# A change to a kernel

A Trainium2 kernel in Tile. Each change is traced through the code before it is run; then its result is given, and at the end why.

## The inputs

From the reference program:

~~~python
D_MODEL = 1024
BATCH = 1
SEQ = 512
DEPTH = 1
RET_HEADS = 4
RET_HEAD_DIM = 128
RET_WIDTH = RET_HEADS * RET_HEAD_DIM
RET_CHUNK = 128
RET_ROPE_BASE = 10000.0
ATT_HEADS = 8
ATT_HEAD_DIM = 64
ATT_WIDTH = ATT_HEADS * ATT_HEAD_DIM
ATT_ROT_DIM = ATT_HEAD_DIM // 4
ATT_ROPE_BASE = 500000.0
MOBA_BLOCK = 256
MOBA_TOPK = 3
QUERY_BLOCK = 128
MIX_WIDTH = RET_WIDTH + ATT_WIDTH
IN_WIDTH = 4 * RET_WIDTH + 3 * ATT_WIDTH
FFN_DIM = 2816
NORM_EPS = 1e-6
kernel_name = "hybrid_retention_moba_macaron"
_drawn_inputs = setup_inputs
def setup_inputs(seed: int = 0) -> dict:
    key = jax.random.key(seed)
    ks = jax.random.split(key, 16)
    L = DEPTH
    def w(k, shape, fan_in):
        return jax.random.normal(k, shape, jnp.float32) * fan_in ** -0.5
    def gain(k, shape):
        return 1.0 + 0.02 * jax.random.normal(k, shape, jnp.float32)
    return {
        "x": jax.random.normal(ks[0], (BATCH, SEQ, D_MODEL), jnp.float32),
        "ffn1_norm_w": gain(ks[1], (L, D_MODEL)),
        "ffn1_w_gate": w(ks[2], (L, D_MODEL, FFN_DIM), D_MODEL),
        "ffn1_w_up": w(ks[3], (L, D_MODEL, FFN_DIM), D_MODEL),
        "ffn1_w_down": w(ks[4], (L, FFN_DIM, D_MODEL), FFN_DIM),
        "mix_norm_w": gain(ks[5], (L, D_MODEL)),
        "w_in": w(ks[6], (L, D_MODEL, IN_WIDTH), D_MODEL),
        "ret_out_beta": gain(ks[7], (L, RET_WIDTH)),
        "q_norm_w": gain(ks[8], (L, ATT_HEAD_DIM)),
        "k_norm_w": gain(ks[9], (L, ATT_HEAD_DIM)),
        "att_out_beta": gain(ks[10], (L, ATT_WIDTH)),
        "w_out": w(ks[11], (L, MIX_WIDTH, D_MODEL), MIX_WIDTH),
        "ffn2_norm_w": gain(ks[12], (L, D_MODEL)),
        "ffn2_w_gate": w(ks[13], (L, D_MODEL, FFN_DIM), D_MODEL),
        "ffn2_w_up": w(ks[14], (L, D_MODEL, FFN_DIM), D_MODEL),
        "ffn2_w_down": w(ks[15], (L, FFN_DIM, D_MODEL), FFN_DIM),
    }
def setup_inputs(seed=0):
    import zlib
    import numpy as np
    out = dict(_drawn_inputs(seed))
    spreads = {}
    factors = {'ffn1_norm_w': 4.677,
     'ret_out_beta': 8.0,
     'q_norm_w': 5.873,
     'k_norm_w': 5.07,
     'att_out_beta': 4.955,
     'ffn2_norm_w': 8.0}
    for name, (base, spread) in spreads.items():
        noise = np.random.default_rng([zlib.crc32(name.encode()), seed]).standard_normal(out[name].shape)
        drawn = base * np.exp(spread * noise) if base else spread * noise
        out[name] = __import__('jax').numpy.asarray(drawn.astype(out[name].dtype))
    for name, factor in factors.items():
        out[name] = (out[name] * factor).astype(out[name].dtype)
    return out
~~~

## The kernel

This version passes the check below.

~~~python
from contextlib import ExitStack
import concourse.bass as bass
import concourse.tile as tile
from concourse import mybir
from concourse._compat import with_exitstack
F32 = mybir.dt.float32
F32R = mybir.dt.float32r
AF = mybir.ActivationFunctionType
OP = mybir.AluOpType
S = 512
D = 1024
KB = 8
F = 2816
FB = 22
RH, RD = 4, 128
AH, AD = 8, 64
EPS = 1e-6
NT = S // 128
@with_exitstack
def tile_layer(ctx: ExitStack, tc: tile.TileContext, x_t, cols_in, wg1, wu1, wd1, w_int, w_inn,
               w_o, wg2, wu2, wd2, ctab, rtab, atab, out):
    nc = tc.nc
    const = ctx.enter_context(tc.tile_pool(name="const", bufs=1))
    NS, NRAW, NSPLIT = 80, 3, 3
    sp = ctx.enter_context(tc.tile_pool(name="sp", bufs=NS))
    wp = ctx.enter_context(tc.tile_pool(name="wp", bufs=4))
    cp = ctx.enter_context(tc.tile_pool(name="cp", bufs=16))
    dp = ctx.enter_context(tc.tile_pool(name="dp", bufs=1, space=bass.MemoryType.DRAM))
    pp = ctx.enter_context(tc.tile_pool(name="pp", bufs=1, space=bass.MemoryType.PSUM))
    BANKS = {"p": 2, "s": 2, "t": 3, "o": 1}
    def slot(dt=F32, shape=(128, 512)):
        return sp.tile(list(shape), dt, name="s", tag="s")
    def bank(tag):
        return pp.tile([128, 512], F32, name=tag, tag=tag, bufs=BANKS[tag])
    def col(n):
        return cp.tile([128, n], F32, name="c", tag="c")
    def f32(ap):
        return ap.bitcast(F32)
    cols = const.tile([128, 34], F32, name="cols")
    nc.sync.dma_start(cols, cols_in)
    NW = [cols[:, 8 * i:8 * i + 8] for i in range(3)]
    BETA_R, BETA_A = cols[:, 24:28], cols[:, 28:32]
    QW, KW = cols[:, 32:33], cols[:, 33:34]
    ct = const.tile([128, 6, 128], F32, name="ct")
    IDENT, MASKT, ROT, HEADM, EVENM, ODDM = (ct[:, i, :] for i in range(6))
    ones_d = const.tile([128, 128], F32, name="ones_d")
    nc.vector.memset(ones_d, 1.0 / D)
    ones_r = const.tile([128, 128], F32, name="ones_r")
    nc.vector.memset(ones_r, 1.0 / RD)
    epsc = const.tile([128, 1], F32, name="epsc")
    nc.vector.memset(epsc, EPS)
    zeroc = const.tile([128, 1], F32, name="zeroc")
    nc.vector.memset(zeroc, 0.0)
    def split_w(src, shape):
        n = shape[1] * shape[2]
        raw = wp.tile([128, 1024], F32, name="raw", tag="raw", bufs=NRAW)
        h = wp.tile([128, 1024], F32R, name="wh", tag="wh", bufs=NSPLIT)
        lo = wp.tile([128, 1024], F32R, name="wl", tag="wl", bufs=NSPLIT)
        nc.sync.dma_start(raw[:, :n].rearrange("p (a b) -> p a b", a=shape[1]), src)
        nc.scalar.activation(h[:, :n], raw[:, :n], AF.Copy)
        nc.vector.tensor_sub(lo[:, :n], raw[:, :n], f32(h[:, :n]))
        r = lambda t: t[:, :n].rearrange("p (a b) -> p a b", a=shape[1])
        return r(h), r(lo)
    def mm3(ps, wh, wl, xh, xl, start, stop):
        nc.tensor.matmul(ps, wh, xh, start=start, stop=False)
        nc.tensor.matmul(ps, wh, xl, start=False, stop=False)
        nc.tensor.matmul(ps, wl, xh, start=False, stop=stop)
    def split(src, n=512, h=None, lo=None):
        h = slot(F32R) if h is None else h
        lo = slot(F32R) if lo is None else lo
        nc.scalar.activation(h[:, :n], src, AF.Copy)
        nc.vector.tensor_sub(lo[:, :n], src, f32(h[:, :n]))
        return h, lo
    tables = [None]
    def logs_and_exps():
        pre = nc.scalar.preload_act_table_set("natural_log_exp_and_others")
        tc.keep_in_program_order(pre)
        tables[0] = pre.ins
    def ln_exp(*args, **kwargs):
        with tc.issue_after(tables[0]):
            nc.scalar.activation(*args, **kwargs)
    def rsqrt(v):
        y, a = slot(), slot()
        ln_exp(y, v, AF.Ln)
        ln_exp(y, y, AF.Exp, scale=-0.5)
        nc.scalar.activation(a, y, AF.Square)
        nc.vector.scalar_tensor_tensor(a, a, -0.5, v, op0=OP.mult, op1=OP.mult)
        nc.vector.scalar_tensor_tensor(a, a, 1.5, y, op0=OP.add, op1=OP.mult)
        return a
    class Stream:
        def __init__(self, nw):
            self.nw, self.parts, self.ssq = nw, [], None
        def add(self, kb, x):
            w = self.nw[:, kb:kb + 1]
            h, lo = slot(F32R), slot(F32R)
            nc.scalar.activation(h, x, AF.Copy, scale=w)
            nc.vector.scalar_tensor_tensor(lo, x, w, f32(h), op0=OP.mult, op1=OP.subtract)
            self.parts.append((h, lo))
            sq = slot()
            nc.scalar.activation(sq, x, AF.Square)
            if self.ssq is None:
                self.ssq = sq
            else:
                nc.gpsimd.tensor_add(self.ssq, self.ssq, sq)
        def stats(self):
            ps = bank("o")
            nc.tensor.matmul(ps, ones_d, self.ssq, start=True, stop=True)
            v = slot()
            logs_and_exps()
            nc.vector.tensor_scalar(v, ps, EPS, None, op0=OP.add)
            self.v, self.r = v, rsqrt(v)
    def ffn(st, x, wg, wu, wd, nxt):
        hs = []
        for fb in range(FB):
            ps = []
            for w, tag in ((wg, "p"), (wu, "s")):
                wh, wl = split_w(w[fb], (128, 8, 128))
                p = bank(tag)
                for kb in range(KB):
                    xh, xl = st.parts[kb]
                    mm3(p, wh[:, kb], wl[:, kb], xh, xl, kb == 0, kb == KB - 1)
                ps.append(p)
            if fb == 0:
                st.stats()
            g, u = slot(), slot()
            nc.vector.tensor_mul(g, ps[0], st.r)
            nc.scalar.activation(g, g, AF.Silu)
            nc.vector.tensor_mul(u, ps[1], st.r)
            nc.vector.tensor_mul(g, g, u)
            hs.append(split(g))
        for db in range(KB):
            p = bank("ps"[db % 2])
            for f0 in range(0, FB, 8):
                n = min(8, FB - f0)
                wh, wl = split_w(wd[db, :, f0:f0 + n, :], (128, n, 128))
                for j in range(n):
                    fb = f0 + j
                    mm3(p, wh[:, j], wl[:, j], hs[fb][0], hs[fb][1], fb == 0, fb == FB - 1)
            y = slot()
            nc.vector.scalar_tensor_tensor(y, p, 0.5, x[db], op0=OP.mult, op1=OP.add)
            x[db] = y
            nxt(db, y)
    x = []
    s1 = Stream(NW[0])
    for kb in range(KB):
        t = slot()
        nc.sync.dma_start(t, x_t[kb])
        x.append(t)
        s1.add(kb, t)
    nc.sync.dma_start(ct, ctab)
    s2 = Stream(NW[1])
    ffn(s1, x, wg1, wu1, wd1, s2.add)
    saved = dp.tile([KB, 128, S], F32, name="saved")
    for kb in range(KB):
        nc.gpsimd.dma_start(saved[kb], x[kb])
    s2.stats()
    V, R = s2.v, s2.r
    pt = bank("o")
    for t in range(NT):
        nc.tensor.transpose(pt[:, t * 128:(t + 1) * 128], R[:, t * 128:(t + 1) * 128], IDENT)
    rc, rc2 = col(4), col(4)
    nc.vector.tensor_copy(rc, pt[:, ::128])
    nc.vector.tensor_mul(rc2, rc, rc)
    def proj(c):
        wh, wl = split_w(w_int[c], (128, 8, 128))
        p = bank("p")
        for kb in range(KB):
            xh, xl = s2.parts[kb]
            mm3(p, wh[:, kb], wl[:, kb], xh, xl, kb == 0, kb == KB - 1)
        return p
    gates = []
    for h in range(RH):
        p = proj(8 + h)
        g = slot()
        nc.vector.tensor_mul(g, p, R)
        nc.scalar.activation(g, g, AF.Silu)
        gates.append(g)
    logs_and_exps()
    def natural(c0):
        ps = [bank("t") for _ in range(3)] + [bank("o")]
        for c in range(4):
            wh, wl = split_w(w_inn[c0 + c], (128, 2, 512))
            for a in range(2):
                kb = 2 * c + a
                xh, xl = s2.parts[kb]
                for t in range(NT):
                    ts = slice(t * 128, (t + 1) * 128)
                    nc.tensor.matmul(ps[t], xh[:, ts], wh[:, a], start=kb == 0, stop=False)
                    nc.tensor.matmul(ps[t], xh[:, ts], wl[:, a], start=False, stop=False)
                    nc.tensor.matmul(ps[t], xl[:, ts], wh[:, a], start=False, stop=kb == KB - 1)
        return ps
    rv, va = [], []
    def ret_v():
        for t, p in enumerate(natural(4)):
            h, lo = slot(F32R), slot(F32R)
            nc.scalar.activation(h, p, AF.Copy, scale=rc2[:, t:t + 1])
            nc.vector.scalar_tensor_tensor(lo, p, rc2[:, t:t + 1], f32(h), op0=OP.mult, op1=OP.subtract)
            rv.append((h, lo))
    def att_v():
        for t, p in enumerate(natural(0)):
            va.append([])
            for half in range(2):
                h, lo = slot(F32R, (128, 2, 192)), slot(F32R, (128, 2, 192))
                nc.gpsimd.memset(f32(h[:, :, 64:128]), 0.0)
                nc.gpsimd.memset(f32(lo[:, :, 64:128]), 0.0)
                src = p[:, half * 256:half * 256 + 256].rearrange("p (a e d) -> p a e d", a=2, e=2)
                for e in range(2):
                    ho, l_o = h[:, :, 128 * e:128 * e + 64], lo[:, :, 128 * e:128 * e + 64]
                    nc.scalar.activation(ho, src[:, :, e, :], AF.Copy, scale=rc[:, t:t + 1])
                    nc.vector.scalar_tensor_tensor(l_o, src[:, :, e, :], rc[:, t:t + 1], f32(ho),
                                                   op0=OP.mult, op1=OP.subtract)
                va[t].append((h, lo))
    mix = [None] * 8
    def ret_qk(h):
        res = []
        for i in range(2):
            p = proj(4 * i + h)
            cs, sn = slot(), slot()
            nc.sync.dma_start(cs, rtab[h, i, 0])
            nc.sync.dma_start(sn, rtab[h, i, 1])
            sw = slot()
            nc.scalar.activation(sw[0:64], p[64:128], AF.Copy)
            nc.scalar.activation(sw[64:128], p[0:64], AF.Copy)
            nc.gpsimd.tensor_mul(sw, sw, sn)
            nc.vector.tensor_mul(cs, p, cs)
            nc.gpsimd.tensor_add(cs, cs, sw)
            res.append(split(cs))
        return res
    def ret_attend(h, qk):
        (qh, ql), (kh, kl) = qk
        sb = [bank("t") for _ in range(3)]
        place = [(0, 0), (1, 0), (2, 0), (1, 384)]
        ah = [slot(F32R) for _ in range(3)]
        al = [slot(F32R) for _ in range(3)]
        for j in range(NT):
            b, c = place[j]
            n = S - 128 * j
            js = slice(128 * j, 128 * j + 128)
            mm3(sb[b][:, c:c + n], kh[:, js], kl[:, js], qh[:, 128 * j:], ql[:, 128 * j:], True, True)
            ad = sp.tile([128, 128], F32, name="ad", tag="ad", bufs=2)
            nc.vector.tensor_mul(ad, sb[b][:, c:c + 128], MASKT)
            nc.vector.tensor_copy(ah[b][:, c:c + 128], ad)
            nc.vector.tensor_sub(al[b][:, c:c + 128], ad, f32(ah[b][:, c:c + 128]))
            if n > 128:
                o = slice(c + 128, c + n)
                nc.scalar.activation(ah[b][:, o], sb[b][:, o], AF.Copy)
                nc.vector.tensor_sub(al[b][:, o], sb[b][:, o], f32(ah[b][:, o]))
        po = bank("o")
        hs = slice(128 * h, 128 * h + 128)
        for j in range(NT):
            b, c = place[j]
            n = S - 128 * j
            vh, vl = rv[j]
            mm3(po[:, 128 * j:], vh[:, hs], vl[:, hs], ah[b][:, c:c + n], al[b][:, c:c + n],
                j == 0, j == NT - 1)
        sq, o = slot(), slot()
        nc.scalar.activation(sq, po, AF.Square)
        nc.scalar.activation(o, po, AF.Copy, scale=BETA_R[:, h:h + 1])
        pm = bank("s")
        nc.tensor.matmul(pm, ones_r, sq, start=True, stop=True)
        nc.gpsimd.tensor_mul(o, o, gates[h])
        nc.vector.scalar_tensor_tensor(sq, V, EPS, pm, op0=OP.mult, op1=OP.add)
        r = rsqrt(sq)
        nc.vector.tensor_mul(o, o, r)
        mix[h] = split(o)
    acs, asn, mask = slot(), slot(), slot()
    nc.sync.dma_start(acs, atab[0])
    nc.sync.dma_start(asn, atab[1])
    nc.sync.dma_start(mask, atab[2])
    def att_qk(pr):
        res = []
        for i, w in ((0, QW), (1, KW)):
            p = proj(12 + 4 * i + pr)
            sq, q = slot(), slot()
            nc.scalar.activation(sq, p, AF.Square)
            nc.scalar.activation(q, p, AF.Copy, scale=w)
            pm = bank("s")
            nc.tensor.matmul(pm, HEADM, sq, start=True, stop=True)
            pq = bank("s")
            nc.tensor.matmul(pq, ROT, q, start=True, stop=True)
            nc.vector.scalar_tensor_tensor(sq, V, EPS, pm, op0=OP.mult, op1=OP.add)
            r = rsqrt(sq)
            t = slot()
            nc.vector.tensor_mul(t, pq, asn)
            nc.gpsimd.tensor_mul(q, q, acs)
            nc.gpsimd.tensor_add(q, q, t)
            nc.vector.tensor_mul(q, q, r)
            res.append(split(q))
        return res
    def att_attend(pr, qk):
        (qh, ql), (kh, kl) = qk
        sums = col(8)
        po = bank("o")
        for half in range(2):
            nb = half + 1
            for e in range(2):
                ds = slice(64 * e, 64 * e + 64)
                pts = [bank("t") for _ in range(nb)]
                for ii in range(2):
                    i = 2 * half + ii
                    n = 128 * (i + 1)
                    ps = bank("s")
                    qs = slice(128 * i, 128 * i + 128)
                    mm3(ps[:, :n], qh[ds, qs], ql[ds, qs], kh[ds, :n], kl[ds, :n], True, True)
                    sm = slot()
                    mx, nm = col(1), col(1)
                    nc.vector.tensor_tensor_reduce(out=sm[:, :n], in0=ps[:, :n], in1=mask[:, S - n:],
                                                   scale=1.0, scalar=-1e30, op0=OP.add, op1=OP.max,
                                                   accum_out=mx)
                    nc.vector.tensor_scalar(nm, mx, -0.125, None, op0=OP.mult)
                    ln_exp(sm[:, :n], sm[:, :n], AF.Exp, scale=0.125, bias=nm,
                           accum_out=sums[:, 2 * i + e:2 * i + e + 1])
                    for j in range(i + 1):
                        b, c = divmod(j, 2)
                        o = 256 * c + 128 * (ii if j < 2 * half + 1 else 0)
                        nc.tensor.transpose(pts[b][:, o:o + 128], sm[:, 128 * j:128 * j + 128], IDENT)
                parts = []
                for b in range(nb):
                    n = 384 if b == nb - 1 else 512
                    h, lo = slot(F32R), slot(F32R)
                    nc.scalar.activation(h[:, :n], pts[b][:, :n], AF.Copy)
                    nc.vector.tensor_sub(lo[:, :n], pts[b][:, :n], f32(h[:, :n]))
                    parts.append((h, lo))
                vs = slice(64 * e, 64 * e + 128)
                for j in range(2 * nb):
                    b, c = divmod(j, 2)
                    n = 256 if j < 2 * half + 1 else 128
                    vh, vl = va[j][pr // 2]
                    h, lo = parts[b]
                    mm3(po[:, 256 * nb - n:256 * nb], vh[:, pr % 2, vs], vl[:, pr % 2, vs],
                        h[:, 256 * c:256 * c + n], lo[:, 256 * c:256 * c + n],
                        e == 0 and j == 0, e == 1 and j == 2 * nb - 1)
        sq, o = slot(), slot()
        nc.scalar.activation(sq, po, AF.Square)
        nc.scalar.activation(o, po, AF.Copy, scale=BETA_A[:, pr:pr + 1])
        pm = bank("s")
        nc.tensor.matmul(pm, HEADM, sq, start=True, stop=True)
        pl = bank("s")
        m = slot()
        nc.vector.tensor_copy(m.rearrange("p (a d) -> p a d", d=64),
                              sums.unsqueeze(2).to_broadcast([128, 8, 64]))
        for i in range(NT):
            qs = slice(128 * i, 128 * i + 128)
            nc.tensor.transpose(pl[:, qs], m[:, qs], IDENT)
        m = slot()
        nc.scalar.activation(m, pl, AF.Square)
        nc.vector.scalar_tensor_tensor(m, m, EPS, pm, op0=OP.mult, op1=OP.add)
        r = rsqrt(m)
        nc.vector.tensor_mul(o, o, r)
        mix[4 + pr] = split(o)
    qa = att_qk(0)
    att_v()
    qr = ret_qk(0)
    for u in range(4):
        att_attend(u, qa)
        if u == 0:
            ret_v()
        if u < 3:
            qa = att_qk(u + 1)
        ret_attend(u, qr)
        if u < 3:
            qr = ret_qk(u + 1)
    s3 = Stream(NW[2])
    order = [4, 0, 5, 1, 6, 2, 7, 3]
    for db in range(KB):
        t = slot()
        nc.gpsimd.dma_start(t, saved[db])
        wh, wl = split_w(w_o[db], (128, 8, 128))
        p = bank("p")
        for n, kb in enumerate(order):
            mm3(p, wh[:, kb], wl[:, kb], mix[kb][0], mix[kb][1], n == 0, n == KB - 1)
        y = slot()
        nc.vector.tensor_add(y, p, t)
        x[db] = y
        s3.add(db, y)
    ffn(s3, x, wg2, wu2, wd2, lambda db, y: nc.sync.dma_start(out[db], y))
def _tables(np):
    f32, f64 = np.float32, np.float64
    def angles(theta, rot):
        half = rot // 2
        inv = f32(theta) ** (-np.arange(half, dtype=f32) * f32(2.0) / f32(rot))
        return np.arange(S, dtype=f32)[None, :] * inv.astype(f32)[:, None]
    ident = np.eye(128, dtype=f32)
    j, i = np.meshgrid(np.arange(128), np.arange(128), indexing="ij")
    maskt = (i >= j).astype(f32)
    rot = np.zeros((128, 128), f32)
    for h in range(2):
        for d in range(8):
            rot[64 * h + 8 + d, 64 * h + d] = 1.0
            rot[64 * h + d, 64 * h + 8 + d] = 1.0
    headm = np.kron(np.eye(2), np.full((64, 64), 1.0 / AD)).astype(f32)
    evenm, oddm = np.zeros((128, 128), f32), np.zeros((128, 128), f32)
    evenm[:64, :64] = 1.0 / AD
    evenm[64, :64] = EPS
    oddm[64:, 64:] = 1.0 / AD
    oddm[0, 64:] = EPS
    ctab = np.stack([ident, maskt, rot, headm, evenm, oddm], axis=1)
    a = angles(10000.0, RD).astype(f64)
    cos, sin = np.concatenate([np.cos(a)] * 2), np.concatenate([-np.sin(a), np.sin(a)])
    t = np.arange(S, dtype=f64)
    rtab = np.zeros((RH, 2, 2, 128, S), f32)
    for h in range(RH):
        lg = np.log(1.0 - 2.0 ** (-5.0 - h))
        for n, g in enumerate((np.exp(lg * t), np.exp(-lg * t) * RD ** -0.5)):
            rtab[h, n, 0] = cos * g
            rtab[h, n, 1] = sin * g
    a = angles(500000.0, 16).astype(f64)
    acos, asin = np.ones((128, S), f64), np.zeros((128, S), f64)
    for h in range(2):
        acos[64 * h:64 * h + 16] = np.concatenate([np.cos(a)] * 2)
        asin[64 * h:64 * h + 16] = np.concatenate([-np.sin(a), np.sin(a)])
    mask = np.zeros((128, S), f32)
    mask[:, 384:] = np.where(j >= i, 0.0, -1e30)
    atab = np.stack([acos.astype(f32), asin.astype(f32), mask])
    return ctab, rtab, atab
def kernel(**inputs):
    import numpy as np
    import concourse.bacc as _bacc
    import concourse.tile as _tile
    from concourse import mybir as _mybir
    from concourse.bass_utils import run_bass_kernel_spmd as _run
    a = {k: np.asarray(v) for k, v in inputs.items()}
    c = np.ascontiguousarray
    def by_out(w):
        k, n = w.shape
        return c(w.reshape(k // 128, 128, n // 128, 128).transpose(2, 1, 0, 3))
    def columns(v):
        return v.reshape(-1, 128).T
    w_in = a["w_in"][0]
    tcols = np.concatenate([w_in[:, 0:512], w_in[:, 512:1024], w_in[:, 1536:2048],
                            w_in[:, 2048:2560], w_in[:, 2560:3072]], axis=1)
    def by_in(w):
        return w.reshape(4, 2, 128, 512).transpose(0, 2, 1, 3)
    ctab, rtab, atab = _tables(np)
    q_w, k_w = a["q_norm_w"][0], a["k_norm_w"][0]
    arrays = {
        "x_t": c(a["x"][0].T).reshape(KB, 128, S),
        "cols": c(np.concatenate([columns(a["ffn1_norm_w"][0]), columns(a["mix_norm_w"][0]),
                                  columns(a["ffn2_norm_w"][0]), columns(a["ret_out_beta"][0]),
                                  columns(a["att_out_beta"][0]),
                                  columns(np.concatenate([q_w, q_w])),
                                  columns(np.concatenate([k_w, k_w]))], axis=1)),
        "wg1": by_out(a["ffn1_w_gate"][0]), "wu1": by_out(a["ffn1_w_up"][0]),
        "wd1": by_out(a["ffn1_w_down"][0]),
        "w_int": by_out(tcols),
        "w_inn": c(np.concatenate([by_in(w_in[:, 3072:3584]), by_in(w_in[:, 1024:1536])])),
        "w_o": by_out(a["w_out"][0]),
        "wg2": by_out(a["ffn2_w_gate"][0]), "wu2": by_out(a["ffn2_w_up"][0]),
        "wd2": by_out(a["ffn2_w_down"][0]),
        "ctab": c(ctab), "rtab": rtab, "atab": atab,
    }
    nc = _bacc.Bacc("TRN2", target_bir_lowering=False, num_devices=1)
    args = [nc.dram_tensor(f"in_{n}_dram", v.shape, _mybir.dt.from_np(v.dtype), kind="ExternalInput").ap()
            for n, v in arrays.items()]
    args.append(nc.dram_tensor("out_0_dram", (KB, 128, S), _mybir.dt.float32, kind="ExternalOutput").ap())
    with _tile.TileContext(nc) as tc:
        tile_layer(tc, *args)
    r = _run(nc, [{f"in_{n}_dram": v for n, v in arrays.items()}], core_ids=[0])
    got = r.results[0]["out_0_dram"]
    return c(got.reshape(D, S).T).reshape(1, S, D)
~~~

## The check

Each version is built for the chip and then run in the instruction-level simulator with its race detector on. The run must end, and the outputs must be finite and agree with the reference within bounds. A version can fail by a data race, a semaphore race, a deadlock, NaN or inf, wrong values, a read of memory that it has not written, or a refusal by the build. The simulator fills memory that was never written with NaN and refuses most reads of bytes that still belong to an earlier tile. Tile gives a tile its slot at its first write; tiles of one tag take their slots in the order in which the code first writes them, while other ready work may be reordered; a deadlock over slots is found when the kernel is built.

## Change 1, to the kernel above

~~~diff
--- before.py
+++ after.py
@@ -21,15 +21,17 @@
                w_o, wg2, wu2, wd2, ctab, rtab, atab, out):
     nc = tc.nc
     const = ctx.enter_context(tc.tile_pool(name="const", bufs=1))
-    NS, NRAW, NSPLIT = 80, 3, 3
+    NS, NRAW, NSPLIT = 62, 2, 2
     sp = ctx.enter_context(tc.tile_pool(name="sp", bufs=NS))
     wp = ctx.enter_context(tc.tile_pool(name="wp", bufs=4))
     cp = ctx.enter_context(tc.tile_pool(name="cp", bufs=16))
     dp = ctx.enter_context(tc.tile_pool(name="dp", bufs=1, space=bass.MemoryType.DRAM))
     pp = ctx.enter_context(tc.tile_pool(name="pp", bufs=1, space=bass.MemoryType.PSUM))
     BANKS = {"p": 2, "s": 2, "t": 3, "o": 1}
+    TAGS = {"s": NS, "qa": 13, "qr": 12}
+    cur = ["s"]
     def slot(dt=F32, shape=(128, 512)):
-        return sp.tile(list(shape), dt, name="s", tag="s")
+        return sp.tile(list(shape), dt, name=cur[0], tag=cur[0], bufs=TAGS[cur[0]])
     def bank(tag):
         return pp.tile([128, 512], F32, name=tag, tag=tag, bufs=BANKS[tag])
     def col(n):
@@ -213,6 +215,7 @@
     mix = [None] * 8
     def ret_qk(h):
         res = []
+        cur[0] = "qr"
         for i in range(2):
             p = proj(4 * i + h)
             cs, sn = slot(), slot()
@@ -225,6 +228,7 @@
             nc.vector.tensor_mul(cs, p, cs)
             nc.gpsimd.tensor_add(cs, cs, sw)
             res.append(split(cs))
+        cur[0] = "s"
         return res
     def ret_attend(h, qk):
         (qh, ql), (kh, kl) = qk
@@ -269,6 +273,7 @@
     nc.sync.dma_start(mask, atab[2])
     def att_qk(pr):
         res = []
+        cur[0] = "qa"
         for i, w in ((0, QW), (1, KW)):
             p = proj(12 + 4 * i + pr)
             sq, q = slot(), slot()
@@ -286,6 +291,7 @@
             nc.gpsimd.tensor_add(q, q, t)
             nc.vector.tensor_mul(q, q, r)
             res.append(split(q))
+        cur[0] = "s"
         return res
     def att_attend(pr, qk):
         (qh, ql), (kh, kl) = qk
~~~

### Trace

1. Hunks in order.
- Constants: `NS` goes from 80 to 62, `NRAW` and `NSPLIT` from 3 to 2 (tags `s`, `raw`, `wh`, `wl`).
- `TAGS` and `cur` are new. `slot` now takes its tag and bufs from `cur[0]`: `s` 62, `qa` 13, `qr` 12.
- `ret_qk`: `cur[0] = "qr"` on entry, `"s"` before the return.
- `att_qk`: the same with `"qa"`.
- No PSUM bank, shape or index changes.

2. Does the space fit? Per partition: `s` 62 × 2048 = 126976; `qa` 26624; `qr` 24576; `ad` 2 × 512 = 1024; `raw`, `wh`, `wl` 6 × 4096 = 24576; `c` 16 × 32 = 512; const with 32-byte padding 160 + 3072 + 512 + 512 + 32 + 32 = 4320. The sum is 208608. The Trainium skill's SBUF page leaves about 208 KiB, so about 4,200 bytes remain. Space closes.

3. Can two buffers of split weights stall? Each `split_w` gives one raw, one h and one lo; the matmuls of that weight follow before the next call in program order. In `ffn`, the up weight takes buffer 2 and the next gate weight waits only for the previous gate's matmuls. No holder waits on a later weight. It closes.

4. Tag `qr`: each trip of `ret_qk` writes `cs`, `sn`, `sw`, h, lo, so 10 tiles per call. Only the 4 split tiles outlive the call. `ret_attend(u, qr)` precedes `ret_qk(u + 1)`, so nothing later in the code is needed to free them. 12 buffers suffice.

5. Tag `qa`: each trip writes `sq`, `q`, `y`, `a`, `t`, h, lo, so 14 per call against 13 buffers. Is the 14th tile stuck? The first trip's `sq`, `q`, `y`, `a` and `t` end with its split, before the second trip's last tile. At most 2 + 7 are live. It closes. `rsqrt` and `split` draw from the current tag, and both helpers restore `"s"`, so `att_attend` and `ret_attend` stay in `s`.

6. Tag `s` during the first `ffn`: does 62 hold the live set? `x` holds 8 tiles, read again by `nc.vector.scalar_tensor_tensor(y, p, 0.5, x[db], ...)` in the down phase. `s1.parts` holds 8 pairs, 16 tiles, read by `mm3` at every fb up to 21. `st.r` holds 1, read at every fb. That is 25. `ssq`, `v` and `y` of the statistics are released.

7. `hs.append(split(g))` adds 2 tiles per fb, all last read by the down loop after fb = 21.
- fb = 0: 25 held, then `g`, `u`, h, lo: peak 29.
- fb = 10: 25 + 20 = 45 held, peak 49.
- fb = 17: 25 + 34 = 59 held. `g` and `u` make 61; h makes 62; lo must wait until `g` or `u` goes. `u` dies at `nc.vector.tensor_mul(g, g, u)`, so lo gets its slot. After the trip 61 are held.
- fb = 18: `g` takes slot 62. `u` needs a 63rd.

8. Can anything free a slot for that `u`? `g` of fb 18 is still read by `tensor_mul(g, g, u)` and by the split, both behind `u`. The 36 `hs` tiles wait for the down loop. The `x` tiles wait for it too. `r` is read by `nc.vector.tensor_mul(u, ps[1], st.r)` itself.

9. Could the tensor engine run ahead to fb = 21 and free the 16 parts? Tags `p` and `s` in PSUM have 2 banks each. The up bank of fb 20 is the one fb 18 used, released only when `u` of fb 18 has read `ps[1]`. So the up matmuls of fb 20 wait for that `u`, and fb 21's stay behind them by the order of first writes to the tag. The last reader of each part is in fb 21. The cycle is closed: `u` of fb 18 needs a slot, the parts need fb 21, fb 21 needs the bank that `u` reads.

10. Could reordering dodge it? Slots of one tag go out in code order, so no down-phase or later tile competes, and delaying work frees nothing. With 80 slots the peak was 25 + 42 + 4 = 71, which agrees with the passing version.

11. Remaining place, the mixer: s2 parts 16, `V` 1, gates 4, `rv` 8, `va` 16, tables 3 come to 48, plus growing `mix`. That is also near 62, but the build meets step 7 first. The second `ffn` has the same 8 + 16 + 1 + 2·fb set, except that its `x` tiles are the `y` of the output loop; it would stall likewise.

12. Weighing: moving the q/k tiles to their own tags is sound, and space fits. The cut of `NS` to 62 ignores `ffn`, whose tiles all stay in `s` and which needs more than 62. The cycle at fb = 18 exists on every schedule. The forecast is a deadlock over slots found when the kernel is built.

Verdict before the run: it deadlocks (chance of passing: 3 in 100).

### Result

The version deadlocked.

~~~text
DeadlockException: Deadlock detected!
Tile s_1526 (needed by I-1529, InstTensorTensor from kernel.py::130) is waiting for a slot of tag 's' (without tag= or offset=, a tile's tag is its name) of pool 'sp' (bufs=62); all of that tag's slots are held by s_100, s_102, s_1027, s_1028, s_103, s_109, s_1099, s_1100, s_111, s_112, s_1171, s_1172, s_118, s_120, s_121, s_1243, s_1244, s_127, s_129, s_130, s_1315, s_1316, s_136, s_138, s_1387, s_1388, s_139, s_145, s_1459, s_1460, s_147, s_148, s_1525, s_223, s_235, s_236, s_307, s_308, s_379, s_380, s_451, s_452, s_523, s_524, s_595, s_596, s_667, s_668, s_739, s_740, s_811, s_812, s_83, s [cut]
Tile s_1644 (needed by I-1645, InstMatmult from kernel.py::67) is waiting for a slot of tag 's' (without tag= or offset=, a tile's tag is its name) of pool 'pp' (bufs=2); all of that tag's slots are held by s_1500, s_1572.
Tile wh_1711 (needed by I-1714, InstActivation from kernel.py::62) is waiting for a slot of tag 'wh' (without tag= or offset=, a tile's tag is its name) of pool 'wp' (bufs=2); all of that tag's slots are held by wh_1639, wh_1680.
Tile p_1685 (needed by I-1686, InstMatmult from kernel.py::67) is waiting for a slot of tag 'p' (without tag= or offset=, a tile's tag is its name) of pool 'pp' (bufs=2); all of that tag's slots are held by p_1541, p_1613.
Tile raw_1782 (needed by I-1785, InstDMACopy from kernel.py::61) is waiting for a slot of tag 'raw' (without tag= or offset=, a tile's tag is its name) of pool 'wp' (bufs=2); all of that tag's slots are held by raw_1710, raw_1752.
If the tiles on a line above must be live at the same time, raise bufs= for their tag or give some of them another tag.
  line 462, in kernel: with _tile.TileContext(nc) as tc:
~~~

## Trying a fix

Step 7 found this: `s_1526` (I-1529, `kernel.py::130`) is the `u` of fb 18, for which none of the 62 `s` slots is free; `s_1525` is likely its `g`. The holder list is cut. Storage for late `hs` pairs is needed; `qa` and `qr` idle there.

~~~diff
--- before.py
+++ after.py
@@ -130,5 +130,7 @@
             nc.vector.tensor_mul(u, ps[1], st.r)
             nc.vector.tensor_mul(g, g, u)
+            cur[0] = "s" if fb < 10 else "qa" if fb < 16 else "qr"
             hs.append(split(g))
+            cur[0] = "s"
         for db in range(KB):
             p = bank("ps"[db % 2])
~~~

Each ffn now keeps 20 hs tiles in s, 12 in qa and 12 in qr, so the gate phase peaks near 49 of 62. The down loop frees them before the mixer, and the mixer's q/k tiles end before the second ffn. The mixer peaks below 62: 56 at the first ret_attend, about 59 in the second att_attend. Space stays at 208608 bytes. The remaining risk is a miscounted mixer tile or an unseen space charge. Chance of passing: 91 in 100.

The patched version passed the check.

The run confirms that the 12 late `hs` pairs fit in the idle `qa` and `qr`, and that 62, 13 and 12 slots carry both `ffn` calls and the mixer; the patched version was not run on a chip. "peaks near 49 of 62" is loose: from `fb = 10` on, 45 tiles are held in `s` and `g` and `u` make 47. "about 59 in the second att_attend" is too high. That call starts with 51 held (the 48, two `mix` pairs, less one gate) and adds at most 4, which gives 55, so the mixer's peak is the 56 at the first `ret_attend`. The patch cures the fault. It gives up tags kept for q/k tiles alone, and early `rtab` loads into `qr`.

## Why change 1 failed

A slot of a tag comes back only after the last use of the tile in it. A tag therefore needs as many slots as the code, in its own order, keeps live at once, unless ready work that frees a slot can be reordered ahead of the waiting write; here, by steps 8 to 10, none can. The rule comes from the code's counts and from the message, which says to raise `bufs=` or to give some tiles another tag. Before the change, 80 slots in tag `s` covered the peak of the gate and up loop.

On a chip. The build stops while the instructions are being ordered, so no program exists and nothing reaches a chip.

The trace in hindsight. The forecast was right, and by the true cause. Steps 7 to 9 decided it, and the message bears them out. The 208608 bytes, 14 tiles per `att_qk`, 10 per `ret_qk` and the mixer's 48 hold when recounted. The peaks of 29 and 49 in step 7 and of 71 in step 10 are each one too high: `u` ends at `nc.vector.tensor_mul(g, g, u)`, before the split writes h, so at most `g`, h and lo are live together and the peaks are 28, 48 and 70. For the same reason, lo of fb 17 in step 7 has no further wait for `u`. The 61 tiles held after fb 17, and so the stall at fb 18, do not change. The patched version ran the mixer and the second `ffn` with `NS` at 62 and passed, so `qa` with 13 and `qr` with 12 suffice, as do two buffers of split weights. That the second `ffn` would have stalled without the patch was not run.

To carry over. When a change moves some tiles to new tags and cuts the shared tag's `bufs`, recount the live tiles in every phase that still uses the shared tag, not only in the phase that was moved.
